# A change to a kernel

A Trainium2 kernel in Tile. Each change is traced through the code before it is run; then its result is given, and at the end why.

## The inputs

From the reference program:

~~~python
D_MODEL = 1024
BATCH = 1
SEQ = 256
DEPTH = 2
HEAD_DIM = 64
A_HEADS = 4
IDX_HEADS = 8
IDX_DIM = 64
DSA_TOPK_MAX = 256
DSA_IDX_SCALE = (IDX_HEADS ** -0.5) * (IDX_DIM ** -0.5)
B_HEADS = 4
MOBA_BLOCK = 256
MOBA_TOPK = 3
MOBA_Q_CHUNK = 64
C_HEADS = 8
Q_BLOCK = 128
D_FF = 2816
ROPE_THETA = 10000.0
RMS_EPS = 1e-6
A_WIDTH = A_HEADS * HEAD_DIM
B_WIDTH = B_HEADS * HEAD_DIM
C_WIDTH = C_HEADS * HEAD_DIM
MIX_WIDTH = A_WIDTH + B_WIDTH + C_WIDTH
IN_SIZES = (A_WIDTH, HEAD_DIM, HEAD_DIM, IDX_HEADS * IDX_DIM, IDX_DIM, IDX_HEADS,
            B_WIDTH, B_WIDTH, B_WIDTH,
            C_WIDTH, C_WIDTH, C_WIDTH, C_HEADS, C_WIDTH)
IN_WIDTH = sum(IN_SIZES)
kernel_name = "hybrid_dsa_moba_fox_macaron"
_drawn_inputs = setup_inputs
def setup_inputs(seed: int = 0) -> dict:
    key = jax.random.key(seed)
    ks = jax.random.split(key, 24)
    def w(k, shape, fan_in):
        return jax.random.normal(k, shape, jnp.float32) * (fan_in ** -0.5)
    def gain(k, shape):
        return 1.0 + 0.05 * jax.random.normal(k, shape, jnp.float32)
    return {
        "x": jax.random.normal(ks[0], (BATCH, SEQ, D_MODEL), jnp.float32),
        "ffn1_norm": gain(ks[1], (DEPTH, D_MODEL)),
        "ffn1_w_gate": w(ks[2], (DEPTH, D_MODEL, D_FF), D_MODEL),
        "ffn1_w_up": w(ks[3], (DEPTH, D_MODEL, D_FF), D_MODEL),
        "ffn1_w_down": w(ks[4], (DEPTH, D_FF, D_MODEL), D_FF),
        "mix_norm": gain(ks[5], (DEPTH, D_MODEL)),
        "w_in": w(ks[6], (DEPTH, D_MODEL, IN_WIDTH), D_MODEL),
        "forget_bias": jax.random.uniform(ks[7], (DEPTH, C_HEADS), jnp.float32, 1.0, 4.0),
        "a_q_norm": gain(ks[8], (DEPTH, HEAD_DIM)),
        "a_k_norm": gain(ks[9], (DEPTH, HEAD_DIM)),
        "b_q_norm": gain(ks[10], (DEPTH, HEAD_DIM)),
        "b_k_norm": gain(ks[11], (DEPTH, HEAD_DIM)),
        "c_q_norm": gain(ks[12], (DEPTH, HEAD_DIM)),
        "c_k_norm": gain(ks[13], (DEPTH, HEAD_DIM)),
        "w_out": w(ks[14], (DEPTH, MIX_WIDTH, D_MODEL), MIX_WIDTH),
        "ffn2_norm": gain(ks[15], (DEPTH, D_MODEL)),
        "ffn2_w_gate": w(ks[16], (DEPTH, D_MODEL, D_FF), D_MODEL),
        "ffn2_w_up": w(ks[17], (DEPTH, D_MODEL, D_FF), D_MODEL),
        "ffn2_w_down": w(ks[18], (DEPTH, D_FF, D_MODEL), D_FF),
    }
def setup_inputs(seed=0):
    import zlib
    import numpy as np
    out = dict(_drawn_inputs(seed))
    spreads = {}
    factors = {'a_q_norm': 6.051,
     'a_k_norm': 5.381,
     'b_q_norm': 6.539,
     'b_k_norm': 7.018,
     'c_q_norm': 6.051,
     'c_k_norm': 5.632}
    for name, (base, spread) in spreads.items():
        noise = np.random.default_rng([zlib.crc32(name.encode()), seed]).standard_normal(out[name].shape)
        drawn = base * np.exp(spread * noise) if base else spread * noise
        out[name] = __import__('jax').numpy.asarray(drawn.astype(out[name].dtype))
    for name, factor in factors.items():
        out[name] = (out[name] * factor).astype(out[name].dtype)
    return out
~~~

## The kernel

This version passes the check below. Parts that the changes do not touch are left out, as marked.

~~~python
import itertools
from contextlib import ExitStack
import numpy as np
import concourse.bass as bass
import concourse.tile as tile
from concourse import mybir
from concourse._compat import with_exitstack
F32 = mybir.dt.float32
F32R = mybir.dt.float32r
I32 = mybir.dt.int32
AF = mybir.ActivationFunctionType
ALU = mybir.AluOpType
AX = mybir.AxisListType
PSUM = bass.MemoryType.PSUM
P = 128
S = 256
D = 1024
# ... lines 18 to 21 left out
HD = 64
# ... lines 23 to 28 left out
SPLIT_BUFS = 4
LEAD = 2
OUT_TAIL = 3
WARM, BRIDGE = 14, 5
B_TURN, B_STEP, A_ROOT, A_TURN = 18, 20, 22, 26
CHUNKS = [
    ("iq", [(384, 512, 0)]),
    ("ib", [(896, 328, 0), (3272, 8, 328)]),
    ("b", [(1224, 512, 0)]),
    ("a", [(0, 384, 0)]),
    ("ck", [(2248, 512, 0)]),
    ("cq", [(1736, 512, 0)]),
    ("cv", [(2760, 512, 0)]),
# ... lines 42 to 49 stand in the diff
    T = lambda i, t: [("T", i, t)]
    d = lambda f: [("d", f), ("d", f + 1)]
# ... lines 52 to 62 stand in the diff
        self.base, self.split_pool = base, split_pool
        self.raws, self.pieces = [], []
        self.left = []
        self.raw_tiles, self.slot = {}, {}
        self.free = list(range(SLOTS))
        self.hold = False
# ... lines 69 to 76 stand in the diff
        self.pieces.append((src, rids, n, a, pre, pre_rids, after))
        for r in (*rids, *pre_rids):
            self.left[r] += 1
        return len(self.pieces) - 1
    def done(self, rids):
        for r in rids:
            self.left[r] -= 1
            if self.left[r] == 0:
                self.free.append(self.slot[r])
        if rids:
# ... lines 87 to 93 stand in the diff
            if not ok:
                return
            self.free.remove(ok[0])
            n = shape[0] * shape[1]
            t = self.base.tile([P, 2048], F32, name="raw", tag=f"raw{ok[0]}")
            self.slot[self.n_dma] = ok[0]
# ... lines 100 to 105 stand in the diff
        self.issue()
    def load(self, raw, i):
        at, src = self.raws[raw][1][i]
        self.nc.sync.dma_start(self.raw_tiles[raw][at], src)
    def pump(self, count=1):
        for _ in range(count):
            while self.n_pre < min(len(self.pieces), self.n_high + LEAD):
                _, _, _, _, pre, rids, after = self.pieces[self.n_pre]
                if after >= self.n_low:
                    break
                if pre:
                    pre()
                self.n_pre += 1
                self.done(rids)
# ... lines 120 to 135 left out
    def low(self):
        hv, lv = self.split_tiles[self.n_low]
        self.nc.vector.tensor_tensor(lv, self.srcs.pop(self.n_low), hv.bitcast(F32), op=ALU.subtract)
        rids = self.pieces[self.n_low][1]
        self.n_low += 1
        self.done(rids)
    def settle(self, current):
        self.n_done = min([current, *self.held])
    def take(self, hold=False):
        n = self.n_used
        self.settle(n)
        if hold:
            self.held.append(n)
# ... lines 149 to 158 left out
def kernel_body(ctx: ExitStack, tc: tile.TileContext, x, ffn1_norm, ffn1_w_gate, ffn1_w_up, ffn1_w_down,
# ... lines 160 to 162 left out
    cp = ctx.enter_context(tc.tile_pool(name="cp", bufs=1))
    base = ctx.enter_context(tc.tile_pool(name="base", bufs=1))
    split_pool = ctx.enter_context(tc.tile_pool(name="split", bufs=SPLIT_BUFS))
    tp = ctx.enter_context(tc.tile_pool(name="tp", bufs=9))
    sm = ctx.enter_context(tc.tile_pool(name="sm", bufs=4))
    at = ctx.enter_context(tc.tile_pool(name="at", bufs=1))
    psum = ctx.enter_context(tc.tile_pool(name="psum", bufs=1, space=PSUM))
    ctx.enter_context(tc.manual_schedule())
    V, A, G, T = nc.vector, nc.scalar, nc.gpsimd, nc.tensor
    turn = dict(gu=itertools.cycle(range(4)), acc=itertools.cycle(range(4, 8)))
    def bank(tag):
        n = next(turn[tag]) if tag in turn else "CABT".index(tag)
        return psum.tile([P, 512], F32, name="ps_" + tag, tag=f"bank{n}")
    def tmp(n):
        return tp.tile([P, 512], F32, name="tmp", tag="tmp")[:, :n]
    def pair(tag, name):
        return base.tile([P, 2, 512], F32R, name=name, tag=tag)
# ... lines 180 to 186 left out
    grow = tmp(512)[:1], tmp(512)[:1]
    def load_x(t, c):
        cols = slice(512 * c, 512 * c + 512)
        nc.sync.dma_start(trunk[:, t, c], x[0, t * P:(t + 1) * P, cols])
# ... lines 191 to 195 left out
    A.activation(tmp(P), ones, AF.Exp)
    def gains(g, l, tag="ov5"):
        gB = base.tile([P, 2, 512], F32, name="gB", tag=tag)
# ... lines 199 to 201 left out
    def head_gains(l):
        gb = cp.tile([P, 6, HD], F32, name="gb", tag="gb")
        for i, g in enumerate((a_q_norm, a_k_norm, b_q_norm, b_k_norm, c_q_norm, c_k_norm)):
            nc.sync.dma_start(gb[:, i], bass.AP(tensor=g.tensor, offset=g.offset + l * HD, ap=[[0, P], [1, HD]]))
        return gb
    fb = cp.tile([P, DEPTH, 8], F32, name="fb")
    W = Weights(tc, base, split_pool)
    def add_ffn(wg, wu, wd):
        gsrc, usrc, dsrc = (w.rearrange("(k p) c -> p k c", p=P) for w in (wg, wu, wd))
        blocks, whole = {}, {}
        def block(i, kind):
            if (i, kind) not in blocks:
                _, f0, nf = UNITS[i]
                cols = slice(f0 * P, (f0 + nf) * P)
                if UNITS[i][0] == "H":
                    ks = slice(0, 4) if kind == "H0" else slice(4, 8)
                    parts = [(np.s_[:, :, 0:256], gsrc[:, ks, cols]), (np.s_[:, :, 256:512], usrc[:, ks, cols])]
                else:
# ... lines 220 to 240 stand in the diff
        for what in ffn_order():
            if what[0] == "G":
                if what[3] == 0:
# ... lines 244 to 249 stand in the diff
            elif what[0] == "d" and what[1] % 2 == 0:
                down(what[1])
        for f in TAIL[::2]:
            down(f)
    def add_mixer(wi, wo):
        isrc = wi.rearrange("(k p) c -> p k c", p=P)
        osrc = wo.rearrange("(k p) c -> p k c", p=P)
        for _, cols in CHUNKS:
            n = sum(c[1] for c in cols)
            for hf in range(2):
                r = W.add_raw((4, n), [(np.s_[:, :, o:o + w], isrc[:, 4 * hf:4 * hf + 4, c:c + w])
                                       for c, w, o in cols], "in")
                W.add_piece(lambda r=r: W.raw_tiles[r], [r], 4 * n, 4)
        for j in range(0, 8, 2):
            k0 = OUT_ORDER[j]
            r = W.add_raw((2, D), [(np.s_[:], osrc[:, k0:k0 + 2, :])], "out")
            W.add_piece(lambda r=r: W.raw_tiles[r], [r], 2048, 2)
# ... lines 267 to 270 left out
    W.issue(1)
    load_x(1, 0)
    load_x(1, 1)
    W.issue()
# ... lines 275 to 290 left out
    def mm(o, l, r, start, stop):
        T.matmul(o, l, r, start=start, stop=stop, skip_group_check=True)
    def mm3(o, lhs, rhs, start, stop):
        mm(o, lhs[0], rhs[0], start, False)
        mm(o, lhs[0], rhs[1], False, False)
        mm(o, lhs[1], rhs[0], False, stop)
    def rsqrt(dst, src, per, n, tag):
        y = sm.tile([P, 32], F32, name="y_" + tag, tag="y_" + tag, bufs=1)[:, :n]
        V.tensor_scalar(dst, src, per, EPS, op0=ALU.mult, op1=ALU.add)
        G.tensor_tensor(y, dst, minus_half[:, :n], op=ALU.pow)
        return y
    class Entry:
# ... lines 303 to 306 left out
        def square(self, t, c):
            A.activation(tmp(512), trunk[:, t, c], AF.Square, accum_out=self.ss[:, 2 * t + c:2 * t + c + 1])
        def root(self, t0, n):
            a = sm.tile([P, 2], F32, name="msq", tag="msq")[:, :n]
            ss = self.ss.rearrange("p (t c) -> p t c", t=2)[:, t0:t0 + n]
            V.tensor_tensor(a, ss[:, :, 0], ss[:, :, 1], op=ALU.add)
            return rsqrt(a, a, 1.0 / D, n, f"n{t0}")
        def turn(self, t, c):
            ps = bank("acc")
            for j in range(4):
                T.transpose(ps[:, j * P:(j + 1) * P], self.x[t, c][:, j * P:(j + 1) * P], ident)
            return ps
        def split(self, name, tag, src):
            p = pair(tag, name)
            A.copy(p[:, 0], src)
            V.tensor_tensor(p[:, 1], src, p[:, 0].bitcast(F32), op=ALU.subtract)
            return p[:, 0], p[:, 1]
    class FfnEntry(Entry):
# ... lines 325 to 327 left out
        def scale(self, t):
            for c in range(2):
                self.x[t, c] = tmp(512)
                V.scalar_tensor_tensor(self.x[t, c], trunk[:, t, c], self.r[t], self.gB[c], op0=ALU.mult, op1=ALU.mult)
        def mid(self):
            self.x00, self.x01 = self.turn(0, 0), self.turn(0, 1)
            self.ops = dict(P1=self.split("A11", "xa0", self.x00), P2=self.split("A12", "xa1", self.x01))
        def end(self):
            x10, x11 = self.turn(1, 0), self.turn(1, 1)
            self.ops["A21"] = self.split("A21", "ov5", x10)
            self.ops["P4"] = self.split("A22", "ov2", x11)
            a, s1, s2, s4 = (tmp(512) for _ in range(4))
            low = []
            def high(op, name, tag, src):
                p = pair(tag, name)
                A.copy(p[:, 0], src)
                low.append(lambda: V.tensor_tensor(p[:, 1], src, p[:, 0].bitcast(F32), op=ALU.subtract))
                self.ops[op] = p[:, 0], p[:, 1]
# ... lines 346 to 352 stand in the diff
                yield
                low.pop()()
# ... lines 355 to 361 stand in the diff
                yield
                low.pop()()
                high("P7", "S3", "ov1", a)
                yield
                low.pop()()
                yield
            todo = steps()
            for i in range(8):
                after(7 + 2 * i, lambda: next(todo))
    class MixEntry(Entry):
        def first(self, t, c):
            self.x[t, c] = tmp(512)
            V.tensor_tensor(self.x[t, c], trunk[:, t, c], self.gB[c], op=ALU.mult)
# ... lines 375 to 378 left out
        def scale(self, t):
# ... lines 380 to 392 left out
    def after(n, fn):
        late.append((clock[0] + n, fn))
    def run_late(all=False):
        for x in [x for x in late if all or x[0] <= clock[0]]:
            late.remove(x)
            x[1]()
    def tick():
        clock[0] += 1
        run_late()
        W.pump()
    def threes(items):
        for order in ((0, 0), (1, 0), (0, 1)):
            for o, lhs, rhs, start, stop in items:
                mm(o, lhs[order[0]], rhs[order[1]], start and order == (0, 0), stop and order == (0, 1))
    def down_part(acc, j, lhs, w, start, stop, cols=slice(0, 512), o=None):
        t, c = divmod(j, 2)
        return (acc[j][:, cols] if o is None else o, lhs(t),
                [v[:, 512 * c + cols.start:512 * c + cols.stop] for v in w], start, stop)
    def tail(acc, lhs, taken, ks, factor, nxt, between=()):
        ws = {}
        for k in ks:
            ws[k] = taken(k)
        def part(j, some, cols=slice(0, 512), o=None):
            threes([down_part(acc, j, lhs(k), ws[k], o is not None and k == ks[0], k == ks[-1], cols, o) for k in some])
        def residual(t, c, ps, cols=slice(0, 512)):
            d = trunk[:, t, c, cols]
            V.scalar_tensor_tensor(d, ps, factor, d, op0=ALU.mult, op1=ALU.add)
        if nxt:
            W.pump()
# ... lines 422 to 424 left out
        for j in range(4):
            t, c = divmod(j, 2)
            some = ks[-1:] if j < len(between) else ks
            if nxt is None:
                for cols in (slice(0, 512),) if j < 3 else (slice(0, 256), slice(256, 512)):
                    o = None
                    if cols.start:
                        residual(t, c, acc[j][:, cols], cols)
                        o = bank("gu")[:, :256]
                    part(j, some, cols, o)
                    residual(t, c, acc[j][:, cols] if o is None else o, cols)
                    nc.sync.dma_start(out[0, t * P:(t + 1) * P, 512 * c + cols.start:512 * c + cols.stop],
                                      trunk[:, t, c, cols])
                continue
            if j == 2 and len(some) > 1:
                nxt.scale(0)
            if j == 3:
                part(j, some[:2])
                nxt.mid()
                some = some[2:]
            part(j, some)
            residual(t, c, acc[j])
            nxt.first(t, c)
            if c:
                nxt.rooted(t)
            else:
                W.pump()
            if j == 2 and len(ks) == OUT_TAIL:
                nxt.scale(0)
            if j == 3:
                nxt.scale(1)
        while W.held:
            W.release()
        if isinstance(nxt, MixEntry):
            W.pump()
        return nxt
# ... lines 461 to 467 stand in the diff
        def product(i, op):
            u = units[i]
            where = dict(P1="A", P2="T", P5="T", P6="A", P3="T", P7="A", P4="A")[op]
            start = op in ("P1", "P2", "P5")
            if start:
                u[where] = bank(where)
            w = W.take()
            threes(block_items(u[where], entry.ops[op], w, start, True))
            evict(i, op, u)
            tick()
            tick()
# ... lines 479 to 488 stand in the diff
            u = units[i]
            if t == 0:
                u[kind] = W.take(True)
            half = UNITS[i][0] == "H"
            up = kind in ("B12", "B22")
            begin = kind in ("H0", "B11", "B12")
            if begin:
                u[up, t] = bank(("AT" if up and i == 0 else "CB")[t])
            a = entry.ops[("P1", "A21", "P2", "P4")[t if begin or kind == "B12" else 2 + t]]
            items = block_items(u[up, t], a, u[kind], begin, not begin)
            if i == 0 and (kind, t) == ("B21", 0):
                threes(items[:2])
                entry.end()
                items = items[2:]
            threes(items)
            if t == 1:
                W.release()
            if not begin:
                o = u[False, t]
                if half:
                    after(1, lambda: gated(u, t, o[:, 0:256], o[:, 256:512]))
                else:
                    after(1, lambda: gated(u, t, o, u[True, t] if up else None))
            if (i, kind, t) != (0, "B11", 0):
                tick()
                tick()
        def evict(i, op, u):
            def copied(key, src):
                u[key] = tmp(512)
# ... lines 518 to 533 stand in the diff
            elif op == "P2":
                after(1, g0)
            elif op == "P5":
                after(1, lambda: copied("p5", u["T"]))
            elif op == "P6":
                after(1, lambda: copied("h0", u["A"]))
# ... lines 540 to 556 stand in the diff
            after(1, split)
            for j in range(nf):
                hT[f0 + j, t] = [p[:, s, j * P:(j + 1) * P] for s in range(2)]
        def lhs(f):
            return lambda t: hT[f, t]
        ws = {}
        def taken(f):
            if f % 2 == 0:
                w = W.take(True)
                for j in range(2):
                    ws[f + j] = [v[:, j] for v in w]
            return ws.pop(f)
        def down(f):
            if not acc:
                acc.extend(bank("acc") for _ in range(4))
            w = taken(f)
            for t in range(2):
                threes([down_part(acc, 2 * t + c, lhs(f), w, f == 0, False) for c in range(2)])
            if f % 2:
                W.release()
            tick()
            tick()
        for what in ffn_order():
            if what[0] == "P":
                product(what[1], what[2])
                if what[1:] == (3, "P4") and aside:
                    aside()
            elif what[0] == "G":
                plain(*what[1:])
            elif what[0] == "T":
# ... lines 587 to 595 stand in the diff
    def mixer_tables(l):
        gb = head_gains(l)
        for i in range(4):
            g = gb[:, i]
            if i % 2 == 0:
                G.tensor_tensor(gq, g, eighth, op=ALU.mult)
                g = gq
            gs = g[:, None, :].to_broadcast([P, 2, HD])
            G.tensor_tensor(tab[:, i, 0], cs[:, :, 0:64], gs, op=ALU.mult)
            G.tensor_tensor(tab[:, i, 1, :, 0:32], cs[:, :, 64:96], gs[:, :, 32:64], op=ALU.mult)
            G.tensor_tensor(tab[:, i, 1, :, 32:64], cs[:, :, 96:128], gs[:, :, 0:32], op=ALU.mult)
        G.tensor_tensor(gc, gb[:, 4], gb[:, 5], op=ALU.mult)
        G.tensor_tensor(gc, gc, eighth, op=ALU.mult)
    eighth = cp.tile([P, HD], F32, name="eighth")
    G.memset(eighth, HD ** -0.5)
    def mixer(l, entry, nxt):
        side, count = [], itertools.count()
        step = [0]
        def at_step(n, fn):
            side.append((n, next(count), fn))
        def run_side():
            due = sorted(x for x in side if x[0] <= step[0])
            for x in due:
                x[2]()
            side[:] = [x for x in side if x[0] > step[0]]
        def heads(ap, n):
            return ap.rearrange("p (h d) -> p h d", h=n)
        def rope(x, ta, tb, E=G):
            n = x.shape[1]
            bc = lambda a: a[:, None, :].to_broadcast([P, n, a.shape[1]])
            b = tp.tile([P, S], F32, name="swapped", tag="swapped", bufs=1)
            b = heads(b[:, :n * HD], n)
            G.tensor_tensor(b[:, :, 0:32], x[:, :, 32:64], bc(tb[:, 0:32]), op=ALU.mult)
            G.tensor_tensor(b[:, :, 32:64], x[:, :, 0:32], bc(tb[:, 32:64]), op=ALU.mult)
            E.tensor_tensor(x, x, bc(ta), op=ALU.mult)
            E.tensor_tensor(x, x, b, op=ALU.add)
        def scale_heads(dst, x, rs):
            n = dst.shape[1]
            wide = x.to_broadcast([P, n, HD]) if x.shape[1] < n else x
            G.tensor_tensor(dst, wide, rs[:, :, None].to_broadcast([P, n, HD]), op=ALU.mult)
        def squares(ps, t, n):
            sq = tmp(64 * n)
            A.activation(sq, ps, AF.Square, scale=entry.r[:, t:t + 1])
            return heads(sq, n)
        def square_sums(ss, sq):
            V.tensor_reduce(ss, sq, axis=AX.X, op=ALU.add)
        def head_rs(ss, n, tag):
            return rsqrt(ss, ss, 1.0 / HD, n, tag)
        def minus(rs, n, tag):
            m = sm.tile([P, 32], F32, name="minus_" + tag, tag="minus_" + tag, bufs=1)[:, :n]
            G.tensor_scalar(m, rs, -1.0, None, op0=ALU.mult)
            return m
        def evac(dst, ps, t, scale=None):
            A.activation(dst, ps, AF.Copy, scale=entry.r[:, t:t + 1])
        def stack(x):
            q = tp.tile([P, 512], F32R, name="stacked", tag="tmp").rearrange("p (h s d) -> p h s d", h=4, s=2)
            x = heads(x, 4)
            A.copy(q[:, :, 0], x)
            V.tensor_tensor(q[:, :, 1], x, q[:, :, 0].bitcast(F32), op=ALU.subtract)
            return q.rearrange("p h s d -> p h (s d)")
        def queries_T(dst, qs):
            for j in range(2):
                ps = bank("acc")
                for i in range(2):
                    for t in range(2):
                        mm(ps[:, i * S + t * P:i * S + (t + 1) * P], qs[t][:, 2 * j + i], identr, i + t == 0, True)
                A.copy(dst[:, 2 * j:2 * j + 2], ps.rearrange("p (h s) -> p h s", h=2))
        def keys_T(dst, ks):
            n = dst.shape[2]
            for j in range(0, n, 2):
                m = min(2, n - j)
                ps = bank("acc")
                for i in range(m):
                    for t in range(2):
                        T.transpose(ps[:, i * S + t * P:i * S + (t + 1) * P], ks[t][:, j + i], ident)
                src = ps[:, :m * S].rearrange("p (h s) -> p h s", h=m)
                A.copy(dst[:, 0, j:j + m], src)
                V.tensor_tensor(dst[:, 1, j:j + m], src, dst[:, 0, j:j + m].bitcast(F32), op=ALU.subtract)
        def products(o, q, k, start, stop):
            mm(o, q, k[0], start, False)
            mm(o, q, k[1], False, stop)
        st = {}
        def post_iq(ps):
            rot = base.tile([P, 2, 2, S], F32, name="iqr", tag="ov0")
            rot = [[rot[:, t, jj] for jj in range(2)] for t in range(2)]
            for t in range(2):
                for jj in range(2):
                    evac(rot[t][jj], ps[t][:, jj * S:(jj + 1) * S], t)
                    rope(heads(rot[t][jj], 4), cs[:, t, 0:64], cs[:, t, 64:128], V)
            qs = {}
            def split(jj):
                qs[jj] = [stack(rot[t][jj]) for t in range(2)]
            def turn_iq(jj):
                if jj == 0:
                    st["iqT"] = base.tile([P, 2, 4, S], F32R, name="iqT", tag=f"raw{SLOTS - 1}")
                queries_T(st["iqT"][:, jj], qs[jj])
            for jj in range(2):
                at_step(7 + jj, lambda jj=jj: split(jj))
                at_step(9 + jj, lambda jj=jj: turn_iq(jj))
        def post_ib(ps):
# ... lines 696 to 700 left out
            both = base.tile([P, 2, 2, S], F32, name="br", tag="ov1")
            st["bkr"] = [both[:, 1, t] for t in range(2)]
            rot = [both[:, 0, t] for t in range(2)]
            ikd = [at.tile([P, 2, HD], F32, name=f"ikd{t}", tag=f"kd{t}") for t in range(2)]
# ... lines 705 to 707 left out
            for t in range(2):
                x = small[t][:, None, 0:64]
                rope(x, cs[:, t, 0:64], cs[:, t, 64:128], V)
                V.tensor_copy(ikd[t], x.to_broadcast([P, 2, HD]))
                V.tensor_tensor(lf[:, t], small[t][:, 72:80], fb[:, l], op=ALU.add)
                V.tensor_scalar(st["iw"][:, t], small[t][:, 64:72], IDX_SCALE, None, op0=ALU.mult)
            sq = []
            for t in range(2):
                evac(rot[t], ps[t][:, 72:328], t)
                sq.append(squares(ps[t][:, 72:328], t, 4))
                rope(heads(rot[t], 4), tab[:, 2, 0, t], tab[:, 2, 1, t])
# ... lines 719 to 725 left out
            def bq_turn():
                st["bqT"] = base.tile([P, 4, S], F32R, name="bqT", tag="qs")
# ... lines 728 to 730 left out
            def log_sigmoid():
                A.activation(la, lf, AF.Abs)
                A.activation(la, la, AF.Exp, scale=-1.0)
                A.activation(la, la, AF.Ln, bias=1.0)
                V.scalar_tensor_tensor(lf, lf, 0.0, la, op0=ALU.min, op1=ALU.subtract)
                A.activation(la[:, 0, 0:1], ones[:, 0:1], AF.Exp)
            at_step(13, log_sigmoid)
            st["ikT"] = at.tile([P, 2, 1, S], F32R, name="ikT", tag="ikT")
            at_step(10, lambda: keys_T(st["ikT"], [d.rearrange("p a b -> p (a b)")[:, None] for d in ikd]))
            def index(t, heads_):
                n = P * (t + 1)
                b = bank("acc")
# ... lines 743 to 746 left out
                rl = tmp(512)
                A.activation(rl[:, :n4], b[:, :n4], AF.Relu)
                sc = st["score"][t]
                for i, h in enumerate(heads_):
                    first = h == 0
                    V.scalar_tensor_tensor(sc, rl[:, i * n:(i + 1) * n], st["iw"][:, t, h:h + 1],
                                           st["cmask"][t] if first else sc, op0=ALU.mult, op1=ALU.add)
# ... lines 754 to 770 left out
            def amask():
# ... lines 772 to 776 left out
                V.tensor_scalar(am, am, NEG, None, op0=ALU.mult)
# ... lines 778 to 781 left out
            def cumsum():
                b = bank("acc")
                mm(b[:, 0:16], tri, lf.rearrange("p t h -> p (t h)"), True, False)
                mm(b[:, 8:16], ones, lf[:, 0], False, True)
                for t in range(2):
                    c = b[:, 8 * t:8 * t + 8]
                    V.tensor_copy(cqa[t][:, :, 64], c)
                    V.tensor_scalar(cka[t][:, :, 65], c, -1.0, None, op0=ALU.mult)
            at_step(16, cumsum)
        def post_a(ps):
            ss = sm.tile([P, 2, 5], F32, name="ssa", tag="ss")
            rot = base.tile([P, 2, S], F32, name="aqr", tag="ov0")
            rot = [rot[:, t] for t in range(2)]
            ak = [at.tile([P, 1, HD], F32, name=f"ak{t}", tag=f"ak{t}") for t in range(2)]
            akd = [at.tile([P, 2, HD], F32, name=f"akd{t}", tag=f"kd{t}") for t in range(2)]
            sq = []
            for t in range(2):
# ... lines 799 to 801 left out
                sq.append(squares(ps[t][:, :320], t, 5))
                rope(heads(rot[t], 4), tab[:, 0, 0, t], tab[:, 0, 1, t])
# ... lines 804 to 814 left out
            def a_turn():
                st["aqT"] = base.tile([P, 4, S], F32R, name="aqT", tag="qs")
                st["akT"] = at.tile([P, 2, 1, S], F32R, name="akT", tag="ikT")
# ... lines 818 to 821 left out
        def post_b(ps):
# ... lines 823 to 825 left out
            for t in range(2):
                evac(rot[t], ps[t][:, :256], t)
                evac(va[t][:, 1:5, 0:64], heads(ps[t][:, 256:512], 4), t)
                sq.append(squares(ps[t][:, :256], t, 4))
                rope(heads(rot[t], 4), tab[:, 3, 0, t], tab[:, 3, 1, t])
            def bk_norm():
# ... lines 832 to 834 left out
                for t in range(2):
                    twice = tmp(512).rearrange("p (h s d) -> p h s d", h=4, s=2)
                    G.tensor_tensor(twice, heads(rot[t], 4)[:, :, None, :].to_broadcast([P, 4, 2, HD]),
                                    rs[:, 4 * t:4 * t + 4, None, None].to_broadcast([P, 4, 2, HD]), op=ALU.mult)
                    bk.append(twice.rearrange("p h s d -> p h (s d)"))
            def bk_turn():
                st["bkT"] = base.tile([P, 2, 4, S], F32R, name="bkT", tag=f"raw{SLOTS - 1}")
# ... lines 842 to 845 left out
            def qk_b(kind, h):
                return st["bqT"][:, h], [st["bkT"][:, c, h] for c in range(2)]
            run_heads([("B", h) for h in range(4)], qk_b, "acc", lambda i, fn: at_step(B_STEP + i, fn), 2)
        c_ss = at.tile([P, 2, 2, 8], F32, name="c_ss", tag="c_ss")
        def c_sums(i, dst, ps, when):
            sq = []
            for t in range(2):
                evac(dst[t][:, :, 0:64], heads(ps[t], 8), t)
                sq.append(squares(ps[t], t, 8))
# ... lines 855 to 860 left out
        def post_cq(ps):
            c_sums(1, cqa, ps, 25)
            for t in range(2):
                q = cqa[t][:, :, 0:64]
                G.tensor_tensor(q, q, gc[:, None, :].to_broadcast([P, 8, HD]), op=ALU.mult)
# ... lines 866 to 875 left out
        def post_cg(ps):
            hr = sm.tile([P, 2], F32, name="hr", tag="hr")
            V.tensor_scalar(hr, entry.r, 0.5, None, op0=ALU.mult)
            sg = base.tile([P, 2, 512], F32, name="sg", tag="sg")
# ... lines 880 to 889 left out
        def run_heads(hs, qk, tag, emit=None, lag=1):
            pj, pt, op = {}, {}, {}
            def scores(i):
                kind, h = hs[i]
# ... lines 894 to 904 left out
                for t, c in enumerate((slice(0, P), slice(P, 3 * P))):
                    scale = -1.0
                    if kind != "C":
                        col = (5 * t if kind == "A" else 4 * t) + h
                        scale = st["r" + kind.lower()][:, col:col + 1]
# ... lines 910 to 918 left out
            def flip(i):
# ... lines 920 to 923 left out
                (A.copy if emit or i % 2 else V.tensor_copy)(d, b[:, :3 * P])
                pt[i] = d
                del pj[i]
            def values(i):
                kind, h = hs[i]
                vi = dict(A=0, B=1 + h, C=5 + h)[kind]
                e = i % 2
                b = bank(tag)[:, :130].rearrange("p (t c) -> p t c", t=2)
# ... lines 932 to 939 left out
                o = op[i // 2][:, :, e * HD:(e + 1) * HD]
                if kind == "C":
                    for t in range(2):
                        V.scalar_tensor_tensor(o[:, t], b[:, t, 0:64], ri[:, t:t + 1],
                                               st["sg"][:, t, h * HD:(h + 1) * HD], op0=ALU.mult, op1=ALU.mult)
                else:
                    V.tensor_tensor(o, b[:, :, 0:64], ri[:, :, None].to_broadcast([P, 2, HD]), op=ALU.mult)
            def outT(i):
                kind, h = hs[2 * i]
                k = dict(A=0, B=2, C=4)[kind] + h // 2
                o = op.pop(i)
                b = bank(tag)
                for t in range(2):
                    T.transpose(b[:, t * P:(t + 1) * P], o[:, t], ident)
                if k % 2 == 0:
                    homes[k // 2] = pair(("ov3", "ov2", "ov4", "ov0")[k // 2], "oT")
                hh, hl = homes[k // 2][:, k % 2, :S], homes[k // 2][:, k % 2, S:]
                A.copy(hh, b[:, :S])
                V.tensor_tensor(hl, b[:, :S], hh.bitcast(F32), op=ALU.subtract)
                oT[k] = (hh, hl)
            if emit is None:
                return scores, exps, flip, values, outT
            for i, (kind, h) in enumerate(hs):
# ... lines 963 to 968 left out
        oT, homes = {}, {}
        posts = dict(iq=post_iq, ib=post_ib, a=post_a, b=post_b, ck=post_ck, cq=post_cq, cv=post_cv, cg=post_cg)
        def stepped():
            step[0] += 1
            run_side()
            W.pump()
        for name, cols in CHUNKS:
            n = sum(c[1] for c in cols)
            ps = [bank("gu") for _ in range(2)]
            def project(tks, w):
                threes([(ps[t][:, :n], entry.at(t, k), [v[:, k % 4] for v in w], k == 0, k == KT - 1) for t, k in tks])
            if name == "iq":
                ws = [W.take(True) for _ in range(2)]
# ... lines 982 to 986 left out
                for _ in range(2):
                    W.release()
            else:
                for u in range(4):
                    if u % 2 == 0:
                        w = W.take()
# ... lines 993 to 998 left out
        W.release_hold()
        acc = [bank("acc") for _ in range(4)]
        def lhs(k):
            return lambda t: [v[:, t * P:(t + 1) * P] for v in oT[k]]
        ws = {}
        def taken(k):
            j = OUT_ORDER.index(k)
            if j % 2 == 0:
                w = W.take(True)
# ... lines 1008 to 1010 left out
        def out_halves():
            for j in range(8 - OUT_TAIL):
                w = taken(OUT_ORDER[j])
                for b in (0, 2):
                    threes([down_part(acc, b + c, lhs(OUT_ORDER[j]), w, j == 0, False) for c in range(2)])
                    if b:
                        if j % 2:
                            W.release()
                        W.pump()
# ... lines 1020 to 1022 left out
        def c_T(hp_):
            cT[hp_] = base.tile([P, 2, 2, S], F32, name="cT", tag=f"xa{hp_}")
            for j, src in enumerate((cqa, cka)):
                b = bank("gu")
                for i in range(2):
                    for t in range(2):
                        T.transpose(b[:66, i * S + t * P:i * S + (t + 1) * P], src[t][:, 2 * hp_ + i, :], ident)
                (V.tensor_copy if j else A.copy)(cT[hp_][:66, j], b[:66].rearrange("p (a b) -> p a b", a=2))
        def qk_ac(kind, h):
            if kind == "A":
                return st["aqT"][:, h], [st["akT"][:, c, 0] for c in range(2)]
            return [cT[h // 2][:66, j, h % 2] for j in range(2)]
        hs = [("A", h) for h in range(4)] + [("C", h) for h in range(8)]
        scores, exps, flip, values, outT = run_heads(hs, qk_ac, "gu")
        n = len(hs)
        next(halves)
        for i in range(n + 1):
            if i < n:
                scores(i)
            if i == n - 1:
                nxt = nxt()
# ... lines 1044 to 1049 left out
            if i not in (3, 5, 9, n):
                next(halves)
# ... lines 1052 to 1057 left out
        return tail(acc, lhs, taken, OUT_ORDER[8 - OUT_TAIL:], 1.0, nxt,
                    (lambda: values(n - 1), lambda: outT(n // 2 - 1), lambda: None))
    def before_mixer(l):
        if l == 0:
            V.tensor_copy(identr, ident)
            V.memset(causal[:, P:2 * P], 0.0)
            for t in range(2):
                V.tensor_scalar(causal[:, 2 * t * P:(2 * t + 1) * P], future, NEG, None, op0=ALU.mult)
# ... lines 1066 to 1070 left out
    warm = bank("gu")
    for i in range(WARM):
        mm(warm[:, :P], ones, ones, i == 0, i == WARM - 1)
    gB = [bank("acc") for _ in range(2)]
# ... lines 1075 to 1080 left out
    W.pump()
    for c in range(2):
        entry.square(1, c)
    entry.scale(0)
    W.low()
# ... lines 1086 to 1089 left out
    entry.scale(1)
    W.pump()
    for l in range(DEPTH):
        entry = ffn(entry, lambda: mix_entry(l), lambda: before_mixer(l))
        entry = mixer(l, entry, lambda: ffn_entry(ffn2_norm, l, "xa2"))
        entry = ffn(entry, (lambda: ffn_entry(ffn1_norm, l + 1)) if l + 1 < DEPTH else None)
_INS = ["x", "ffn1_norm", "ffn1_w_gate", "ffn1_w_up", "ffn1_w_down", "mix_norm", "w_in", "forget_bias",
        "a_q_norm", "a_k_norm", "b_q_norm", "b_k_norm", "c_q_norm", "c_k_norm", "w_out",
        "ffn2_norm", "ffn2_w_gate", "ffn2_w_up", "ffn2_w_down"]
def _constants(np):
    inv = (1.0 / np.power(10000.0, np.arange(0, HD, 2, dtype=np.float64) / HD)).astype(np.float32)
    ang = np.arange(S, dtype=np.float32)[:, None] * inv[None, :]
    c, s = np.cos(ang), np.sin(ang)
    rot = np.concatenate([c, c, -s, s], axis=1).astype(np.float32).reshape(2, P, P)
    i = np.arange(P)
    return np.ascontiguousarray(np.concatenate(
        [np.eye(P), i[:, None] <= i[None, :], i[None, :] > i[:, None], rot[0], rot[1]], axis=1), dtype=np.float32)
def kernel(**inputs):
    import numpy as np
    import concourse.bacc as bacc
    from concourse.bass_utils import run_bass_kernel_spmd
    nc = bacc.Bacc("TRN2", target_bir_lowering=False, num_devices=1, dynamic_dma_scratch_size=1024)
    arrays, args = {}, []
    for name in _INS + ["const"]:
        a = _constants(np) if name == "const" else np.ascontiguousarray(inputs[name])
        arrays[f"in_{name}_dram"] = a
        args.append(nc.dram_tensor(f"in_{name}_dram", a.shape, mybir.dt.from_np(a.dtype),
                                   kind="ExternalInput").ap())
    args.append(nc.dram_tensor("out_0_dram", (1, S, D), F32, kind="ExternalOutput").ap())
    with tile.TileContext(nc) as tc:
        kernel_body(tc, *args)
    r = run_bass_kernel_spmd(nc, [arrays], core_ids=[0])
    return r.results[0]["out_0_dram"]
~~~

## The check

Each version is built for the chip and then run in the instruction-level simulator with its race detector on. The run must end, and the outputs must be finite and agree with the reference within bounds. A version can fail by a data race, a semaphore race, a deadlock, NaN or inf, wrong values, a read of memory that it has not written, or a refusal by the build. The simulator fills memory that was never written with NaN and refuses most reads of bytes that still belong to an earlier tile. Tile gives a tile its slot at its first write; tiles of one tag take their slots in the order in which the code first writes them, while other ready work may be reordered; a deadlock over slots is found when the kernel is built. The race detector takes semaphore waits and drains, with what follows from them, as order. Queue order serves between TensorE's matmuls and transposes, except in the row-tile case below; on another engine it does not order a compute instruction's write after an earlier compute instruction's read, whatever the distance. It also counts as data races, when nothing orders them, two engines on one PSUM bank and 32-partition quadrant, reads included; two matmuls from different row tiles of one tiling mode into one bank and quadrant; and two Pool instructions in which different Q7 cores both read or both write the same 16 partitions, the cores being counted from each operand's start partition. A wait on an engine's compute instruction covers its earlier compute instructions. Most reads of SBUF or PSUM bytes last written under another tensor's name are refused, padding included.

## Change 1, to the kernel above

~~~diff
--- before.py
+++ after.py
@@ -42,8 +42,9 @@
     ("cg", [(3280, 512, 0)]),
 ]
 OUT_ORDER = [2, 3, 0, 1, 4, 5, 6, 7]
-UNITS = [("P", 0, 4), ("S", 4, 4), ("P", 8, 4), ("S", 12, 4), ("P", 16, 4), ("H", 20, 2)]
-TAIL = [14, 15, 20, 21]
+UNITS = [("P", 0, 4), ("S", 4, 4), ("P", 8, 4), ("S", 12, 4), ("S", 16, 4), ("H", 20, 2)]
+TAIL = [16, 17, 18, 19]
+HOMES = [("qs", "sg"), ("ov3", "ov4"), ("qs", "sg"), ("ov3", "ov4"), ("qs", "sg"), ("xa0", "xa1")]
 def ffn_order():
     g = lambda i, k, *ts: [("G", i, k, t) for t in ts or (0, 1)]
     p = lambda i, n: [("P", i, f"P{n}")]
@@ -52,11 +53,10 @@
     return [*g(0, "B11", 0), *g(0, "B21", 0), *g(0, "B11", 1), *g(0, "B21", 1), *g(0, "B12"), *g(0, "B22"),
             *g(2, "B11", 0), *T(0, 0), *g(2, "B11", 1), *p(1, 1), *T(0, 1), *g(2, "B21"), *p(1, 2), *d(0), *p(1, 5),
             *d(2), *p(1, 6), *g(2, "B12"), *p(1, 3), *p(1, 7), *g(2, "B22"), *T(1, 0), *p(1, 4),
-            *g(4, "B11", 0), *T(2, 0), *g(4, "B11", 1), *p(3, 1), *T(2, 1), *g(4, "B21"), *T(1, 1), *d(8), *p(3, 2),
-            *d(10), *p(3, 5), *d(4), *p(3, 6), *g(4, "B12"), *p(3, 3), *d(6), *p(3, 7), *g(4, "B22"), *T(3, 0),
-            *p(3, 4),
-            *g(5, "H0", 0), *T(4, 0), *g(5, "H0", 1), *g(5, "H1", 0), *T(4, 1), *g(5, "H1", 1), ("d", 16), *T(3, 1),
-            ("d", 17), *d(18)[:1], *T(5, 0), *T(5, 1), *d(18)[1:], *d(12)]
+            *p(3, 1), *T(2, 0), *T(2, 1), *p(3, 2), *d(8), *T(1, 1), *p(3, 5), *d(10), *p(3, 6), *d(4), *p(3, 3),
+            *d(6), *p(3, 7), *g(5, "H0"), *T(3, 0), *p(3, 4), *p(4, 1), *g(5, "H1"), *T(3, 1), *p(4, 2), *d(12),
+            *p(4, 5), *p(4, 6), *d(14), *T(5, 0), *p(4, 3), *T(5, 1), *p(4, 7), ("d", 20), *T(4, 0), *p(4, 4),
+            ("d", 21), *T(4, 1)]
 class Weights:
     def __init__(self, tc, base, split_pool):
         self.nc = tc.nc
@@ -69,8 +69,8 @@
         self.split_tiles, self.srcs = {}, {}
         self.n_dma = self.n_pre = self.n_high = self.n_low = self.n_used = self.n_done = 0
         self.held = []
-    def add_raw(self, shape, parts, stage):
-        self.raws.append((shape, parts, stage))
+    def add_raw(self, shape, parts, stage, more=None):
+        self.raws.append((shape, parts, stage, more))
         self.left.append(0)
         return len(self.raws) - 1
     def add_piece(self, src, rids, n, a, pre=None, pre_rids=(), after=-1):
@@ -87,7 +87,7 @@
             self.issue()
     def issue(self, limit=None):
         while self.n_dma < min(len(self.raws), limit or len(self.raws)):
-            shape, parts, stage = self.raws[self.n_dma]
+            shape, parts, stage, more = self.raws[self.n_dma]
             if stage == "in":
                 self.hold = True
             ok = [x for x in self.free if x < SLOTS - 1 or not self.hold]
@@ -100,6 +100,8 @@
             self.raw_tiles[self.n_dma] = t[:, :n].rearrange("p (a b) -> p a b", a=shape[0])
             for i in range(len(parts)):
                 self.load(self.n_dma, i)
+            if more is not None:
+                self.nc.gpsimd.dma_start(self.raw_tiles[self.n_dma], more, accum_op=ALU.add)
             self.n_dma += 1
     def release_hold(self):
         self.hold = False
@@ -220,21 +222,27 @@
                     src = gsrc if kind in ("B11", "B21") else usrc
                     k0 = 4 if kind in ("B21", "B22") else 0
                     parts = [(np.s_[:], src[:, k0:k0 + 4, cols])]
-                blocks[i, kind] = W.add_raw((4, 512), parts, "ffn")
+                more = gsrc[:, 0:4, cols] if UNITS[i][0] == "S" and kind == "B12" else None
+                blocks[i, kind] = W.add_raw((4, 512), parts, "ffn", more)
             return blocks[i, kind]
         def raw(i, kind):
             return W.raw_tiles[blocks[i, kind]]
         def plain(i, kind, op=None):
             whole[i, op] = W.add_piece(lambda: raw(i, kind), [block(i, kind)], 2048, 4)
         def summed(i, op):
-            p, q, home, prior = dict(P5=("B12", "B11", "B12", None), P6=("B22", "B12", "B12", "P5"),
-                                     P7=("B12", "B11", "B11", "P1"), P4=("B21", "B12", "B21", "P2"))[op]
+            if op == "P5":
+                rids = [blocks[i, "B12"]]
+                whole[i, op] = W.add_piece(lambda: raw(i, "B12"), rids, 2048, 4)
+                return
+            p, q, home, sign, prior = dict(P6=("B22", "B12", "B12", ALU.add, "P5"),
+                                           P7=("B12", "B11", "B11", ALU.subtract, "P1"),
+                                           P4=("B21", "B12", "B21", ALU.add, "P2"))[op]
             for r in (p, q):
                 block(i, r)
             def pre():
-                V.tensor_tensor(raw(i, home), raw(i, p), raw(i, q), op=ALU.subtract)
+                V.tensor_tensor(raw(i, home), raw(i, p), raw(i, q), op=sign)
             whole[i, op] = W.add_piece(lambda: raw(i, home), [block(i, home)], 2048, 4, pre,
-                                       [blocks[i, r] for r in (p, q)], whole[i, prior] if prior else -1)
+                                       [blocks[i, r] for r in (p, q)], whole[i, prior])
         def down(f):
             r = W.add_raw((2, D), [(np.s_[:], dsrc[:, f:f + 2, :])], "ffn")
             W.add_piece(lambda: W.raw_tiles[r], [r], 2048, 2)
@@ -244,6 +252,8 @@
                     plain(what[1], what[2])
             elif what[0] == "P":
                 if what[2] in ("P1", "P2", "P3"):
+                    if what[2] == "P1":
+                        block(what[1], "B12")
                     plain(what[1], dict(P1="B11", P2="B21", P3="B22")[what[2]], what[2])
                 else:
                     summed(what[1], what[2])
@@ -346,7 +356,7 @@
             def steps():
                 A.copy(a, x10)
                 yield
-                V.tensor_tensor(s1, x11, a, op=ALU.add)
+                V.tensor_tensor(s1, a, x11, op=ALU.subtract)
                 yield
                 high("P5", "S1", "xa2", s1)
                 V.tensor_tensor(s2, s1, self.x00, op=ALU.subtract)
@@ -355,7 +365,7 @@
                 high("P6", "S2", "xa3", s2)
                 yield
                 low.pop()()
-                V.tensor_tensor(s4, self.x01, s2, op=ALU.subtract)
+                V.tensor_tensor(s4, self.x01, s2, op=ALU.add)
                 yield
                 high("P3", "S4", "ov0", s4)
                 V.tensor_tensor(a, self.x00, a, op=ALU.subtract)
@@ -461,7 +471,6 @@
     def ffn(entry, nxt, aside=None):
         units = [{} for _ in UNITS]
         hT, acc = {}, []
-        last = len(UNITS) - 1
         def block_items(o, a, w, start, stop):
             return [(o, [v[:, k * P:(k + 1) * P] for v in a], [v[:, k] for v in w], start and k == 0, stop and k == 3)
                     for k in range(4)]
@@ -479,10 +488,8 @@
         def gated(u, t, g, up=None):
             n = g.shape[1]
             if f"h{t}" not in u:
-                a = tmp(n)
-                A.activation(a, g, AF.Tanh, scale=0.5)
-                V.scalar_tensor_tensor(a, a, 1.0, g, op0=ALU.add, op1=ALU.mult)
-                u[f"h{t}"] = a
+                u[f"h{t}"] = tmp(n)
+                A.activation(u[f"h{t}"], g, AF.Silu)
             if up is not None:
                 V.tensor_tensor(u[f"h{t}"], up, u[f"h{t}"], op=ALU.mult)
         def plain(i, kind, t):
@@ -518,16 +525,13 @@
                 A.copy(u[key], src)
             def g0():
                 V.tensor_tensor(u["g0"], u["T"], u["g0"], op=ALU.add)
-                u["a0"] = tmp(512)
-                A.activation(u["a0"], u["g0"], AF.Tanh, scale=0.5)
-                after(1, lambda: V.scalar_tensor_tensor(u["a0"], u["a0"], 1.0, u["g0"], op0=ALU.add, op1=ALU.mult))
+                A.activation(u["g0"], u["g0"], AF.Silu)
             def h0():
-                V.tensor_tensor(u["h0"], u["T"], u["h0"], op=ALU.add)
-                V.tensor_tensor(u["h0"], u["h0"], u["a0"], op=ALU.mult)
+                V.tensor_tensor(u["h0"], u["T"], u["h0"], op=ALU.subtract)
+                V.tensor_tensor(u["h0"], u["h0"], u["g0"], op=ALU.mult)
             def h1():
                 u["h1"] = tmp(512)
-                A.activation(u["h1"], u["A"], AF.Tanh, scale=0.5)
-                V.scalar_tensor_tensor(u["h1"], u["h1"], 1.0, u["A"], op0=ALU.add, op1=ALU.mult)
+                A.activation(u["h1"], u["A"], AF.Silu)
                 V.tensor_tensor(u["h1"], u["h1"], u["p5"], op=ALU.mult)
             if op == "P1":
                 after(1, lambda: copied("g0", u["A"]))
@@ -540,17 +544,16 @@
             elif op == "P3":
                 after(1, h0)
             elif op == "P7":
-                V.tensor_tensor(u["p5"], u["A"], u["p5"], op=ALU.add)
+                V.tensor_tensor(u["p5"], u["p5"], u["A"], op=ALU.subtract)
             elif op == "P4":
                 after(1, h1)
         def flip(i, t):
             u = units[i]
             _, f0, nf = UNITS[i]
-            ps = bank("TA"[t] if i == last else "T")
+            ps = bank("CB"[t] if i in (2, 4, 5) else "C" if (i, t) == (1, 1) else "T")
             for j in range(nf):
                 T.transpose(ps[:, j * P:(j + 1) * P], u[f"h{t}"][:, j * P:(j + 1) * P], ident)
-            homes = dict(S=("ov3", "ov4"), P=("qs", "sg"), H=("xa2", "xa3"))
-            p = pair(homes[UNITS[i][0]][t], "hT")
+            p = pair(HOMES[i][t], "hT")
             def split():
                 A.copy(p[:, 0, :nf * P], ps[:, :nf * P])
                 V.tensor_tensor(p[:, 1, :nf * P], ps[:, :nf * P], p[:, 0, :nf * P].bitcast(F32), op=ALU.subtract)
@@ -587,9 +590,9 @@
                 flip(*what[1:])
             else:
                 down(what[1])
-                if what[1] == 18 and nxt:
+                if what[1] == 14 and nxt:
                     nxt = nxt()
-        return tail(acc, lhs, taken, TAIL, 0.25, nxt)
+        return tail(acc, lhs, taken, TAIL, 0.5, nxt)
     tab = at.tile([P, 4, 2, 2, HD], F32, name="tab")
     gc = at.tile([P, HD], F32, name="gc")
     gq = at.tile([P, HD], F32, name="gq")
~~~

### Trace

1. Hunks in order.
- UNITS makes unit 4 an "S" unit, TAIL becomes 16 to 19, and HOMES names the hT tags per unit.
- `ffn_order` is rewritten after `*p(1, 4)`.
- `add_raw`/`issue` gain `more`, a Pool accumulating DMA into a raw tile.
- `add_ffn`: B12 is loaded as up+gate for S units, is queued at P1, and the sums change sign.
- `steps`: S1 and S4 change sign.
- `gated`/`evict`: Silu replaces Tanh, and h0 and p5 become subtractions.
- `flip`: banks C, B or T and HOMES.
- `nxt` is called at d 14, and the factor becomes 0.5.

2. Is the algebra still right? With x00..x11 as A11..A22, S1=A21-A22, S2=S1-A11, S4=A12+S2 and S3=A11-A21. The weights are T1=B11+B12, T2=B22+T1, P7's T2-B11=B22+B12, and P4's B21+T2.
- g0 is P1+P2 = A11B11+A12B21.
- h0 is P5+P3-(P1+P6). P1+P6 is (A21-A22)(B11+B12+B22)-A11B12-A11B22, so the difference is A11B12+A12B22, the up half.
- p5-A is P5-(P1+P6+P7). P1+P6+P7 is A21B11-A22(B11+B12+B22), so the result is A21B12+A22B22.
- After P4, bank A holds A21B11+A22B21.

All four blocks are right. The old `(tanh+1)*g` was 2 silu, so 0.25 to 0.5 matches. Values close.

3. Raw lifetimes. P5 now reads B12 directly, and P6's `pre` overwrites B12 with `after` set to `whole[i, "P5"]`. `if after >= self.n_low: break` keeps that write behind P5's low part. P7 waits likewise on P1 and P4 on P2. B12 is counted by P5, by P6 (piece and pre), by P7 and by P4, so its slot is not freed early.

4. The accumulating DMA: `nc.gpsimd.dma_start(self.raw_tiles[self.n_dma], more, accum_op=ALU.add)`. The Trainium skill's DMA page gives accumulation to SWDGE only, and this is issued from Pool. Source and destination are both [128, 4, 512] fp32 with no cast. The destination is one named tile that the Sync DMA just wrote, so Tile's tracking orders the pair. Descriptors are 128 x 4 = 512 runs, 32 per engine plus one for completion. How `dynamic_dma_scratch_size=1024` maps to ring room is not printed, and no fault is shown.

5. Homes. Units 0, 2 and 4 share qs/sg. d(0) and d(2) precede T(2,0), and d(8) and d(10) precede T(4,0). Units 1 and 3 share ov3/ov4, and d(4) and d(6) precede T(3,0). Unit 5 takes xa0/xa1, the tags of P1's and P2's A operands. Their last readers are g(5,"H1") (P2 for t=0), p(4,1) and p(4,2), all before T(5,0). Closed.

6. PSUM tags: "CABT" gives C=bank0, A=bank1, B=bank2, T=bank3, one slot each. `flip` defers its reader: `after(1, split)`, which runs only in a later `tick`.
- T(2,0) takes C and T(2,1) takes B. p(3,2) then writes T and ticks, so the splits run. Closed.
- T(1,1) takes C, then p(3,5) writes T. Closed.
- T(3,0) takes T, then p(3,4) continues in A and ticks. Closed.
- T(5,0) on C, T(5,1) on B and T(4,0) on C are each followed by a product or down part on another bank, with ticks. Closed.

7. T(3,1): the order is `*g(5,"H1"), *T(3,1), *p(4,2)`. For (3,1) `flip` takes "T", writes four transposes and queues the split. `product(4,"P2")` follows with no tick between: `where` is T, `start` is true, so `u[where] = bank(where)` makes a new bank3 tile, and `threes(...)` writes it. Only afterwards does `tick()` emit the split that reads the old bank3 tile. So the new tile's first write stands in the code ahead of the old tile's last readers, and bank3 has one slot. The old order had `g(2, "B21")` between T(0,1) and p(1,2), and d(8) between T(1,1) and p(3,2).

8. Does that lock? The matmul needs the old tile's release, which needs the split. Per engine there is no cycle: the split sits on ScalarE and VectorE, and its only producers are the earlier transposes. A scheduler that may move ready work past the blocked matmul gets through; one that keeps the traced order across engines cannot give the slot. This one is possible, not certain.

9. The end of the list: `("d", 21), *T(4, 1)]`. `down(21)` ticks twice, then T(4,1) runs: `flip` allocates the pair tile on "sg", sets hT[16..19, 1], and queues the split one tick ahead. The loop ends and `return tail(acc, lhs, taken, TAIL, 0.5, nxt)` follows. In the old list `*d(18)[1:], *d(12)` came last, and their ticks ran everything pending.

10. Does `tail` run the split? Its printed lines call `W.pump()`, `part`, `residual`, and nxt's `first`, `rooted`, `scale` and `mid`. None is `tick` or `run_late`. Lines 422 to 424 are left out. `run_late(all=False)` takes an `all` argument with no printed caller, so a flush could stand there. Parts j=0 and j=1 read t=0 only; j=2 reads hT[16, 1], which is the unwritten pair tile if no flush has run.

11. Follow the printed code. After the first `ffn`, the mixer advances by `stepped`, which runs `run_side` and `W.pump`, not `run_late`. The split would then be emitted only at the next ffn's first tick. It reads T(4,1)'s bank2 tile, so that tile stays live. Meanwhile the mixer's `bank("gu")` cycles banks 0 to 3 and must first-write bank2 in its first two chunks. Those chunks feed everything before the next ffn, and the split comes later on the same ScalarE and VectorE streams. The tail's matmuls also read the sg tile before its writer. That is a cycle over a slot, found at the build, with a read of unwritten bytes beside it.

12. tmp slots: unit 4 keeps g0, p5, h0 and h1, unit 5 two, unit 3 one. The a0 tiles are gone, so nine are not exceeded by what is printed.

13. Weighing. Algebra, raw order and homes hold. Two deferred splits do not fit the new order. T(4,1) has no printed tick before the tail and, as printed, holds bank2 across the mixer. T(3,1) shares bank3 with P2 of unit 4 with no tick between. Both point to a slot deadlock at the build. A hidden flush in `tail`, together with reordering around T(3,1), would let the version pass. A refused read of unwritten hT is the second failure possible.

Verdict before the run: it deadlocks (chance of passing: 39 in 100).

### Result

The version deadlocked.

~~~text
DeadlockException: Deadlock detected!
Tile ps_gu_1498 (needed by I-1548, InstMatmult from kernel.py::302) is waiting for a slot of tag 'bank2' of pool 'psum' (bufs=1); all of that tag's slots are held by ps_B_1395.
Tile raw_1630 (needed by I-1631, InstDMACopy from kernel.py::111) is waiting for a slot of tag 'raw3' of pool 'base' (bufs=1); all of that tag's slots are held by raw_1333.
If the tiles on a line above must be live at the same time, raise bufs= for their tag or give some of them another tag.
  line 1122, in kernel: with tile.TileContext(nc) as tc:
~~~

## Trying a fix

Steps 9 to 11 found this. `ps_B_1395` is T(4,1)'s bank2 tile, whose deferred split has no printed flush before `tail`; `ps_gu_1498`, needed by I-1548, is the mixer's early "gu" tile. The raw3 line, with `raw_1630` waiting for `raw_1333`, is likely downstream. The split must be emitted before `tail`.

~~~diff
--- before.py
+++ after.py
@@ -593,4 +593,5 @@
                 if what[1] == 14 and nxt:
                     nxt = nxt()
+        run_late(True)
         return tail(acc, lhs, taken, TAIL, 0.5, nxt)
     tab = at.tile([P, 4, 2, 2, HD], F32, name="tab")
~~~

`run_late(True)` emits T(4,1)'s split after its transposes and before any tail matmul reads hT[16, 1], so bank2 can be released for the mixer. It takes no tmp tile and pumps no weight. T(3,1) before P2 is no engine cycle, and the message names no bank3 wait. The remaining risk is an independent raw3 wait, or a fault in the accumulating DMA or the values that the deadlock hid. Chance of passing: 83 in 100.

The patched version was refused by the build.

~~~text
ValueError: This dma_start needs 65 read and 33 write descriptors per DMA engine (16 in use): one per contiguous run of the last dimension (two reads per run, because it accumulates), plus one for the semaphore. On the nc.gpsimd queue each engine's descriptor ring holds 63 (dynamic_dma_scratch_size / 16 - 1). Split it into several dma_starts, or make the runs longer. Too many descriptors (out, then in_) for APs raw_106 and in_ffn1_w_gate_dram with shapes [128, 4, 512] and [128, 4, 512]; aps [[2048, 128], [512, 4], [1, 512]] and [[2816, 128], [360448, 4], [1, 512]]
  Generated at kernel.py:104
  line 1123, in kernel: with tile.TileContext(nc) as tc:
~~~

### A second try, on top of the first

The first fault is gone: the message names no slot, and the build now refuses the accumulating DMA. The deadlock had hidden this. For `raw_106` the DMA covers [128, 4, 512], which is 512 runs of 512 elements, or 32 runs for each of 16 engines. Accumulation reads twice per run, so 64 reads plus one for the semaphore make 65. Writes make 33. The ring holds 1024 / 16 - 1 = 63. Step 4 counted 32 plus one and missed the second read. The line set off by the change is `self.nc.gpsimd.dma_start(self.raw_tiles[self.n_dma], more, accum_op=ALU.add)`. A repair can lower the count per DMA. Two DMAs over two k blocks each do that; a larger scratch would take SBUF whose remaining room is not printed. It is the only accumulating or Pool DMA printed.

~~~diff
--- before.py
+++ after.py
@@ -102,5 +102,6 @@
                 self.load(self.n_dma, i)
             if more is not None:
-                self.nc.gpsimd.dma_start(self.raw_tiles[self.n_dma], more, accum_op=ALU.add)
+                for k in (0, 2):
+                    self.nc.gpsimd.dma_start(self.raw_tiles[self.n_dma][:, k:k + 2], more[:, k:k + 2], accum_op=ALU.add)
             self.n_dma += 1
     def release_hold(self):
~~~

Each half has 256 runs, 16 per engine, so 33 reads and 17 writes fit the 63 places. The halves name disjoint bytes, and each waits for the Sync load of the tile. Readers of B12 wait for both. The risk is that two halves together need 66 reads, if ring room were counted over DMAs in flight, and that later checks of races or values have not yet been reached. The algebra holds, so a pass is likely. Chance of passing: 80 in 100.

The patched version passed the check.

The pass confirms that `run_late(True)` and two DMAs of 33 reads suffice together; the second hunk ran only with the first, and the patched version was not run on a chip. The patch cures both faults for the check. It gives up the tick of delay on T(4,1)'s split, and adds one more Pool DMA per S unit. Moving `*T(4, 1)` before `("d", 21)`, which is untried, or raising `dynamic_dma_scratch_size` are other places to mend.

## Why change 1 failed

Two rules decide the case. A PSUM bank tag has one slot, by `bufs=1`, and the slot frees only after the old tile's last reader. So a reader queued with `after` must not come, in its engine's order, behind work that waits for the slot it holds. T(4,1)'s split came on ScalarE and VectorE behind mixer work that needs a `gu` tile in bank2. The old list ended with `*d(18)[1:], *d(12)`, whose ticks ran everything still queued before `tail`, including the splits of T(5,0) and T(5,1).

The second fault was hidden by the first. An accumulating DMA on the Pool queue needs, on each DMA engine, two reads per contiguous run that the engine moves and one for the semaphore. By the build's message, that total must fit a ring of `dynamic_dma_scratch_size / 16 - 1` places on each engine. The kernel before the change prints no Pool DMA, so no printed line could reach this limit. Splitting over the k blocks halves the runs in each DMA and loads the same sum of up and gate weights.

On a chip. The build stops while the instructions are being ordered, so no program exists and nothing reaches a chip.

The trace in hindsight. Steps 9 to 11 decided the deadlock: `*T(4, 1)` last, no tick before `tail`, bank2 wanted by `gu`. Step 10 left room for a hidden flush in left-out lines; the result shows that none saved this version.

Step 13 is false in "Two deferred splits do not fit the new order" and "Both point to a slot deadlock at the build": only T(4,1) does. It is also false that a hidden flush, together with reordering around T(3,1), "would let the version pass": with the flush added, the build refused the accumulating DMA. The patched version keeps `*T(3, 1), *p(4, 2)` unchanged and passes, so the wait of steps 7 and 8 on bank3 is no deadlock. That split waits only for earlier work, which settles step 8's doubt.

The algebra of step 2 and the homes of step 5 recount correctly. Step 4 has the 512 runs right, 32 per engine, but its "32 per engine plus one for completion" fits only the writes. The reads are two per run, 65 in all, and its "no fault is shown" passed over a DMA that the build refuses.

To carry over. When a reordered schedule ends on a step that defers its reader by ticks, check that a tick or flush still emits that reader before anything reads the tile it writes, and ahead of any work on its own engines that waits for its PSUM bank. A new tile of the bank's tag may be written earlier in the code if the reader waits only for earlier work, as at T(3,1). When a change adds an accumulating DMA on the Pool queue, count per DMA engine two reads per contiguous run, plus one for the semaphore, against the descriptor ring.
